# A change to a kernel

A Trainium2 kernel in Tile. Each change is traced through the code before it is run; then its result is given, and at the end why.

## The inputs

From the reference program:

~~~python
D_MODEL = 1024
BATCH = 1
SEQ = 256
DEPTH = 2
GRID_W = 64
CTX_LEN = 256
EPS = 1e-6
ROPE_BASE = 10000.0
ATTN_BLOCK = 128
A_HEADS = 4
A_DK = 128
A_DV = 128
A_WIDTH = A_HEADS * A_DK
HGRN_CHUNK = 16
B_HEADS = 4
B_HALF = 64
B_DV = 2 * B_HALF
B_WIDTH = B_HEADS * B_DV
EVEN_IN = 5 * A_WIDTH + 3 * B_WIDTH
C_HEADS = 16
C_KV_HEADS = 4
C_HEAD_DIM = 64
C_WINDOW = 128
ODD_IN = (C_HEADS + 2 * C_KV_HEADS) * C_HEAD_DIM
N_EXPERTS = 16
N_GROUPS = 4
EXPERTS_PER_GROUP = N_EXPERTS // N_GROUPS
TOP_K = 2
D_EXPERT = 1024
MOE_BLOCK = 128
N_EVEN = (DEPTH + 1) // 2
N_ODD = DEPTH // 2
F32 = jnp.float32
DEPTH_2 = 1
F_GROUP_W = 128
F_WIDTH = D_MODEL // 2
F_GROUPS = F_WIDTH // F_GROUP_W
D_INNER = (3 * D_MODEL) // 2
SSD_HEAD_DIM = 64
SSD_HEADS = D_INNER // SSD_HEAD_DIM
SSD_GROUPS = 4
D_STATE = 128
CONV_W = 3
CHUNK = 128
CONV_CH = D_INNER + 2 * SSD_GROUPS * D_STATE
N_BRANCH = 2
P_IN = F_WIDTH + D_INNER + CONV_CH + 2 * SSD_HEADS + N_BRANCH * D_MODEL
EC_FACTOR = 2
def setup_inputs(seed=0):
    out = dict(first_inputs(seed))
    for name, value in second_inputs(seed + 1).items():
        if name != "x":
            out[name + "_2"] = value
    return out
def setup_inputs(seed=0):
    import zlib
    import numpy as np
    out = dict(_drawn_inputs(seed))
    spreads = {}
    factors = {'hgrn_lb_logits': 3.872,
     'hgrn_onorm_g': 3.215,
     'swa_sink': 8.0,
     'norm_ffn_post_2': 4.029,
     'd_skip_2': 2.953}
    for name, (base, spread) in spreads.items():
        noise = np.random.default_rng([zlib.crc32(name.encode()), seed]).standard_normal(out[name].shape)
        drawn = base * np.exp(spread * noise) if base else spread * noise
        out[name] = __import__('jax').numpy.asarray(drawn.astype(out[name].dtype))
    for name, factor in factors.items():
        out[name] = (out[name] * factor).astype(out[name].dtype)
    return out
~~~

## The kernel

This version passes the check below. Parts that the changes do not touch are left out, as marked.

~~~python
import math
from contextlib import ExitStack
import concourse.bass as bass
import concourse.tile as tile
from concourse import mybir
F = mybir.dt.float32
FR = mybir.dt.float32r
BF = mybir.dt.bfloat16
I32 = mybir.dt.int32
U8 = mybir.dt.uint8
AF = mybir.ActivationFunctionType
OP = mybir.AluOpType
AX = mybir.AxisListType
D = 1024
KT = 8
# ... lines 16 to 18 left out
        self.off, self.n, self.parts = {}, 0, []
    def add(self, name, a):
        a = a.reshape(128, -1)
        self.off[name] = (self.n, a.shape[1])
        self.n += a.shape[1]
        self.parts.append(a)
    def array(self):
        import numpy as np
        return np.ascontiguousarray(np.concatenate(self.parts, axis=1).astype(np.float32, copy=False))
# ... lines 28 to 145 left out
def drive(g):
    while True:
        try:
            next(g)
        except StopIteration as e:
            return e.value
class Weights:
    def __init__(self, tiles, per):
        self.tiles, self.per = tiles, per
    def __call__(self, k, i, j):
        return self.tiles[k // self.per][:, k % self.per, i:j]
class Ahead:
    def __init__(self, k, W, seq):
        self.k, self.W, self.seq, self.w, self.next = k, W, list(seq), {}, None
    def prepare(self):
        self.next = None
        if self.seq and self.seq[0]:
            c0, n, m = self.seq[0]
            if c0 not in self.w:
                self.w = {c0: self.k.wcols(self.W, c0, n)}
            self.next = self.k.parts(self.w[c0], m)
    def take(self, h, n):
        while self.seq[0] is None:
            self.seq.pop(0)
        if self.next is None:
            self.prepare()
        p = self.k.proj3s(self.next, h, n)
        self.seq.pop(0)
        self.prepare()
        return p
class K:
    def __init__(self, tc, A, poff, coff, probe, stop):
# ... lines 178 to 184 stand in the diff
        return self.par[:, o:o + n]
    def C(self, name):
        if name == "ones":
            return self.ones
        for part, off in self.coff.items():
            if name in off:
                o, n = off[name]
                return self.cons[part][:, o:o + n]
    def load_const(self, part, tile, eng=None):
        n = sum(w for _, w in self.coff[part].values())
        (eng or self.nc.scalar).dma_start(tile[:, :n], self.A[part])
        self.cons[part] = tile
    def ps(self, n=512, name="ps"):
        t = self.psum.tile([128, 512], F, name="ps")
        return t[:, :n] if n != 512 else t
    def phase(self, n4, n3, n2, nw=0, keep=False):
        self.end_phase(keep)
        self.nphase += 1
        pool = lambda on, w, n, side: on.enter_context(
            self.tc.tile_pool(name=f"work{w}_{self.nphase}", bufs=n, side=side))
# ... lines 205 to 210 left out
        self.nring = nw
        if nw:
            self.nw = RING - 1
            self.extra = ExitStack()
            self.ring2 = pool(self.extra, 2048, nw, "right")
    def ring2_end(self):
        if self.nring:
            self.extra.close()
        self.nring = 0
    def end_phase(self, keep=False):
# ... lines 221 to 232 left out
    def u4(self, name="u4"):
        return self.big[1024].tile([128, 1024], F, tag="u4", name=name)
    def u3(self, name="u3"):
        return self.big[768].tile([128, 768], F, tag="u3", name=name)
    def u2(self, name="u2"):
        return self.big[512].tile([128, 512], F, tag="u2", name=name)
    def x4(self, name="x"):
        return self.xp.tile([128, 1024], F, tag="x", name=name)
    def sm(self, n, dt=F, name="sm"):
        w = 32 if n <= 32 else 64 if n <= 64 else 128
        return self.smalls[w].tile([128, n], dt, tag=f"s{w}", name=name)
    def keep(self, n, name, dt=F):
        return self.const.tile([128, n], dt, name=name)
    def mm(self, out, lhsT, rhs, start, stop):
        self.nc.tensor.matmul(out, lhsT, rhs, start=start, stop=stop)
    def tr(self, out, in_):
        self.nc.tensor.transpose(out, in_, self.C("id"))
    def copy(self, out, in_, eng=None):
        if eng is None:
            self.flip ^= 1
            eng = "v" if self.flip else "s"
        if eng == "v":
            self.nc.vector.tensor_copy(out, in_)
        else:
            self.nc.scalar.activation(out, in_, AF.Copy)
    def ts(self, out, a, s1, s2=None, op0=OP.mult, op1=None):
        if s2 is None:
            self.nc.vector.tensor_scalar(out, a, s1, None, op0=op0)
        else:
            self.nc.vector.tensor_scalar(out, a, s1, s2, op0=op0, op1=op1 or OP.add)
    def tt(self, out, a, b, op):
        self.nc.vector.tensor_tensor(out, a, b, op=op)
    def mul(self, out, a, b):
        self.tt(out, a, b, OP.mult)
    def add(self, out, a, b):
        self.tt(out, a, b, OP.add)
    def stt(self, out, a, s, b, op0, op1):
        self.nc.vector.scalar_tensor_tensor(out, a, s, b, op0=op0, op1=op1)
    def act(self, out, in_, f, **kw):
        self.nc.scalar.activation(out, in_, f, **kw)
    def wtile(self, k, n):
# ... lines 274 to 287 stand in the diff
    def wrows(self, src, r0=0, n=1024):
        tiles = []
        for j in range(n // 256):
            t = self.wtile(2, 1024)
            self.nc.sync.dma_start(t, src[r0 + 256 * j:r0 + 256 * j + 256].rearrange("(k p) n -> p k n", p=128))
            tiles.append(t)
        return Weights(tiles, 2)
# ... lines 295 to 301 stand in the diff
        self.ts(h, x, -0.5)
        i = self.sm(n, I32, name="rs_i")
        self.nc.vector.tensor_scalar(i, x.bitcast(I32), 1, None, op0=OP.logical_shift_right)
# ... lines 305 to 310 stand in the diff
            y2 = self.sm(n, name="rs_y")
            self.stt(y2, t, 1.5, y, OP.add, OP.mult)
            y = y2
        return y
    def rows(self, cols, nb, out_ps):
        for b in range(nb):
            self.tr(out_ps[:, b * 128:(b + 1) * 128], cols[:, b:b + 1].to_broadcast([128, 128]))
    def square(self, acc, views, j, nt, scale=None):
        s = self.u2(name="sq")
        n = 0
        for i, t in enumerate(views):
            o = s[:, n:n + t.shape[-1]]
            if scale is not None:
                self.act(o, t, AF.Square, scale=scale)
# ... lines 325 to 329 left out
        for b in range(n // 128):
            self.nc.tensor.matmul(acc[32 * b:32 * b + 32, 0:128], self.C("ones")[:, 0:32],
                                  s[:, b * 128:(b + 1) * 128], start=(j == 0), stop=(j == nt - 1),
                                  tile_position=(0, 32 * b))
    def sums(self, acc, nb):
        sb = self.sm(128, name="ssum")
        self.copy(sb[0:32 * nb], acc[0:32 * nb, 0:128])
        ms = self.ps(nb)
        self.mm(ms, sb[0:32 * nb], self.C("grp")[0:32 * nb, 0:nb], True, True)
        return ms
    def rms(self, *a):
        return drive(self.rms_steps(*a))
    def rms_steps(self, cols, width, acc=None):
        n = sum(t.shape[-1] for t in cols[0])
        if acc is None:
            acc = self.ps(128)
# ... lines 346 to 348 left out
        ms = self.sums(acc, n // 128)
# ... lines 350 to 352 left out
        rp = self.ps(n)
# ... lines 354 to 360 left out
        self.act(t, c, AF.Exp, scale=-1.0)
        self.ts(t, t, 1.0, op0=OP.add)
# ... lines 363 to 366 left out
        for _ in self.gemv_steps(*a):
# ... lines 368 to 392 left out
    def stat(self, nparts, rw=None, A=None, S=None, tile=None):
        st = {"n": nparts, "acc": self.ps(128)}
        if rw is not None:
            st.update(A=A, tok=[tile() for _ in range(2 * nparts)])
            ra = self.u2("rwA").rearrange("p (i k e) -> p i k e", i=2, k=KT)
            for i in range(nparts):
                self.mul(ra[:, i], rw, A[:, :, i:i + 1].to_broadcast([128, KT, 32]))
            p = self.ps(2)
            for kt in range(KT):
                self.mm(p[0:32], rw[:, kt, :], S[:, kt, :], kt == 0, kt == KT - 1)
            c = self.sm(2)
            self.copy(c[0:32], p[0:32], "v")
            p = self.ps(32)
            for i in range(nparts):
                self.mm(p[:, 16 * i:16 * i + 16], c[0:32, i:i + 1].to_broadcast([32, 128]), self.C("id")[0:32, 0:16],
                        True, True)
            cb = self.keep(32, "cb")
            self.copy(cb[:, :16 * nparts], p[:, :16 * nparts], "v")
            st.update(ra=ra, c=cb, raw=self.ps(256 * nparts))
        return st
    def stat_add(self, st, views, m):
        self.square(st["acc"], views, m, KT)
        if "raw" in st:
            g = 32 * (m % 4)
            for q, v in enumerate(views):
                self.nc.tensor.matmul(st["raw"][g:g + 32, 256 * q:256 * q + 256], st["ra"][:, q, m, :], v,
                                      start=(m < 4 and q == 0), stop=(m >= 4), tile_position=(0, g),
                                      skip_group_check=True)
            k = m % 4
            if k == 0:
                st["tp"] = [self.ps() for _ in st["tok"]]
            for q, v in enumerate(views):
                xa = self.u2("xa")[:, :256]
                self.act(xa, v, AF.Copy, scale=st["A"][:, m, q:q + 1])
                for b in range(2):
                    self.tr(st["tp"][2 * q + b][:, k * 128:k * 128 + 128], xa[:, b * 128:(b + 1) * 128])
# ... lines 429 to 441 stand in the diff
        self.copy(lt[:, :128 * nb], st["raw"], "s")
        p = self.ps(16 * nb)
        for b in range(nb):
            self.mm(p[:, b * 16:(b + 1) * 16], lt[:, b * 128:(b + 1) * 128], self.C("stk"), True, True)
        lg = self.sm(16 * nb, name="lg")
        l3 = lg.rearrange("p (b n) -> p b n", n=16)
        self.mul(l3, p.rearrange("p (b n) -> p b n", n=16), r.unsqueeze(2).to_broadcast([128, nb, 16]))
        l4 = lg.rearrange("p (q b n) -> p q b n", b=2, n=16)
        for q in range(st["n"]):
            self.add(l4[:, q], l4[:, q], st["c"][:, 16 * q:16 * q + 16].unsqueeze(1).to_broadcast([128, 2, 16]))
        return kr, lg
    def shift_rows(self, S, i):
        t = self.u4("srow")
        for j in range(2):
            p = self.ps()
            for k in range(4):
                self.tr(p[:, k * 128:(k + 1) * 128], S[:, 4 * j + k, i:i + 1].to_broadcast([128, 128]))
            self.copy(t[:, j * 512:(j + 1) * 512], p)
        return t
    def normmod(self, parts, A, S, rp=None):
        if rp is None:
            rp = self.rms(list(zip(*[X for X, _ in parts])), D)
# ... lines 464 to 466 left out
        for j in range(0, KT, per):
# ... lines 468 to 475 left out
    def first_norm(self, parts, cs, mod):
        acc = self.ps(128)
# ... lines 478 to 482 left out
        rp = self.ps()
# ... lines 484 to 489 left out
        for half in range(2):
# ... lines 491 to 511 left out
        return bass.AP(tensor=t.tensor, offset=t.offset + off, ap=[list(t.ap[0])] + [list(d) for d in dims])
# ... lines 513 to 531 left out
    def weave(self, *streams):
        live = [s if isinstance(s, tuple) else (s, 1) for s in streams]
        cond = {}
        while live:
            moved = False
            for s, n in list(live):
                for _ in range(n):
                    if cond.get(s) is not None and not cond[s]():
                        break
                    moved = True
                    try:
                        cond[s] = next(s)
                    except StopIteration:
                        live.remove((s, n))
                        break
            assert moved
    def even(self, hT, fill):
        W = self.A["even_w_in"][0]
# ... lines 550 to 552 left out
        w, got = {}, set()
# ... lines 554 to 609 left out
        def rotary(name, out, h):
            p = yield from unit(name, h)
            raw = self.u2("raw")
# ... lines 613 to 644 left out
        on = self.keep(1, "on_half")
# ... lines 646 to 669 left out
    def hgrn(self, h, FH, q, v, Y, on, have_v):
        nc = self.nc
        qc = 0.5 / math.sqrt(128.0)
        if True:
# ... lines 674 to 735 left out
            S = {}
# ... lines 737 to 767 left out
        rp = yield from self.rms_steps([[p]], 128)
        self.stt(y, y, g, rp, OP.mult, OP.mult)
    def rope_apply(self, out, raw, n=256):
        pr = self.ps(256)
        self.mm(pr, self.C("rot"), raw[:, :256], True, True)
        t = self.u2("rt")
        self.mul(t[:, :256], pr, self.C("sin"))
        self.mul(out[:, :256], raw[:, :256], self.C("cos"))
        self.add(out[:, :256], out[:, :256], t[:, :256])
# ... lines 777 to 782 left out
        nc.vector.tensor_reduce(ls, pr, axis=AX.X, op=OP.add)
# ... lines 784 to 794 left out
        mx, sm = self.sm(2), self.sm(2)
# ... lines 796 to 817 left out
        at = self.u2("at")
# ... lines 819 to 825 left out
    def out_proj(self, ws, YT, modT, gm, parts, st):
        n = 256 * len(parts)
        nxt = self.parts(ws[0], 0)
        for m in range(KT):
            p = self.proj3s(nxt, YT, n)
            if m < 7:
                nxt = self.parts(ws[(m + 1) // 4], (m + 1) % 4)
# ... lines 833 to 843 left out
        self.nc.vector.tensor_reduce(m, v, axis=AX.X, op=OP.max)
# ... lines 845 to 848 left out
        self.nc.vector.tensor_reduce(m2, eq, axis=AX.X, op=OP.max)
# ... lines 850 to 854 left out
        self.nc.vector.tensor_reduce(out, t, axis=AX.X, op=OP.add)
    def counts(self, M, nb, l):
# ... lines 857 to 861 left out
        pre = self.keep(n, f"pre{l}").rearrange("p (b n) -> p b n", n=16)
# ... lines 863 to 871 left out
    def route_steps(self, p, nb, l, after_counts=None):
# ... lines 873 to 876 left out
        self.act(aff, p, AF.Exp, scale=-1.0)
        self.ts(aff, aff, 1.0, op0=OP.add)
# ... lines 879 to 912 left out
        M = self.sm(n, BF, name="Mb").rearrange("p (b n) -> p b n", n=16)
        self.add(M, oh1, oh2)
        pre, cnt = self.counts(M, nb, l)
# ... lines 916 to 931 left out
    def moe0(self, htok, srow, st, parts, modT):
# ... lines 933 to 949 left out
        def routing():
            res["rt"] = yield from self.route_steps(lg, 4, 0, lanes)
        self.weave(routing(), tokens())
        rt, cnt, rest = res["rt"]
        e, r, wt = rt[:, 0:2], rt[:, 2:4], rt[:, 4:6]
        iota = self.C("iota")
        pt = self.ps(32)
        hits = self.u2("hits").bitcast(BF).rearrange("p (k b n) -> p k b n", k=2, b=4)
        for k in range(2):
            for b in range(4):
                self.ts(hits[:, k, b], iota, r[:, k, b:b + 1], op0=OP.is_equal)
# ... lines 961 to 966 left out
        def gather(x):
            xg = self.u4("xg")
            nc.gpsimd.indirect_dma_start(
                out=xg, out_offset=None, in_=h2d[0:512],
                in_offset=bass.IndirectOffsetOnAxis(ap=idx[:, x:x + 1], axis=0))
            return xg
        xg = [gather(0), gather(1)]
        rest()
# ... lines 975 to 989 stand in the diff
        def silu(x, pg):
            s[x] = self.u4("sg")
            for half, p in enumerate(pg):
                self.act(s[x][:, half * 512:(half + 1) * 512], p, AF.Silu)
        def times(x, pu):
            for half, p in enumerate(pu):
                c = slice(half * 512, (half + 1) * 512)
                self.mul(s[x][:, c], s[x][:, c], p)
# ... lines 998 to 1005 stand in the diff
                silu(x, pg)
                if py:
                    store(x - 1, py)
            def next_x(x=x):
                if x < 15:
# ... lines 1011 to 1017 stand in the diff
                xT = nxt["x"]
                pg = self.product(xT, self.wrows(Wg[x + 1]), {2: lambda: times(x, pu), 5: hidden})
# ... lines 1020 to 1049 stand in the diff
                             OP.mult, OP.add)
                    self.stat_add(st, [X[m + k]], m + k)
                yield None
        return finish
    def overflow(self, l, T, C, rt, cnt, ov, store_h, parts, modT):
        nc, tc, A = self.nc, self.tc, self.A
        nb, NB = T // 128, (T - C + 127) // 128
# ... lines 1057 to 1060 left out
        nc.vector.tensor_reduce(mi, cnt, axis=AX.X, op=OP.max)
        most = nc.values_load(mi[0:1, 0:1], min_val=0, max_val=T)
        with tc.If(most > C):
# ... lines 1064 to 1067 left out
            fd = self.dram.tile([T + 128, 1024], F, name=f"fd{l}")
            for b in range(nb + 1):
                nc.gpsimd.dma_start(fd[b * 128:(b + 1) * 128, :], z)
            otok = self.dram.tile([ns + 1024, 1], I32, name=f"otok{l}")
            ow = self.dram.tile([ns + 1024, 1], F, name=f"ow{l}")
            n = ns // 128 + 8
            pad = self.sm(1)
            self.ts(pad, self.C("lane")[:, 0:1], float(T), op0=OP.add)
# ... lines 1076 to 1080 left out
            tgt, tr = v(self.sm(2 * nb)), v(self.sm(2 * nb))
# ... lines 1082 to 1097 left out
            Wg, Wu, Wd = A["moe_w_gate"][l], A["moe_w_up"][l], A["moe_w_down"][l]
            ix, wx = self.keep(1, f"ix{l}", I32), self.keep(1, f"wx{l}")
            xg, hT = self.u4("xgo"), self.u4("hTo").rearrange("p (k n) -> p k n", k=8)
            xT = self.u4("xTo").rearrange("p (k n) -> p k n", k=8)
            wb = [self.u4("wo") for _ in range(2)]
            pb = [self.ps() for _ in range(4)]
            with tc.For_i(0, 16) as e:
                ne = nc.values_load(ci[0:1, bass.ds(e, 1)], min_val=0, max_val=T)
                for r in range(NB):
                    with tc.If(ne > C + 128 * r):
# ... lines 1108 to 1110 left out
                        nc.gpsimd.indirect_dma_start(out=xg, out_offset=None, in_=h2d,
                                                     in_offset=bass.IndirectOffsetOnAxis(ap=ix, axis=0))
# ... lines 1113 to 1141 left out
        X, i = part
# ... lines 1143 to 1150 left out
    def split(self, w, hi, lo):
        self.act(hi.bitcast(FR), w, AF.Copy)
        self.tt(lo.bitcast(FR), w, hi, OP.subtract)
# ... lines 1154 to 1165 left out
    def parts(self, w, m):
        hi, lo = (self.u4(t).rearrange("p (k n) -> p k n", k=8) for t in ("hi", "lo"))
        for j in range(2):
            self.split(w.tiles[j][:, :, m * 128:(m + 1) * 128], hi[:, 4 * j:4 * j + 4], lo[:, 4 * j:4 * j + 4])
        return hi, lo
    def proj3s(self, hl, h, n):
        hi, lo = hl
        p = self.ps(n)
        for kt in range(KT):
            for j, (a, x) in enumerate(((hi, h[0]), (hi, h[1]), (lo, h[0]))):
                self.mm(p, a[:, kt, :].bitcast(FR), x[kt][:, :n], kt == 0 and j == 0, kt == KT - 1 and j == 2)
        return p
    def rows_product(self, src, nk, x):
        acc = [self.ps() for _ in range(4)]
        for k in range(nk):
# ... lines 1181 to 1185 left out
            for m in range(8):
                c = slice(m * 128, (m + 1) * 128)
                o = acc[m // 2][:, (m % 2) * 256:(m % 2) * 256 + 256]
                for j, (a, b) in enumerate(((hi, h[0]), (hi, h[1]), (lo, h[0]))):
                    self.nc.tensor.matmul(o, a[:, c].bitcast(FR), b, start=(k == 0 and j == 0 and m % 2 == 0),
                                          stop=(k == nk - 1 and j == 2), skip_group_check=True)
            yield None
        return [acc[m // 2][:, (m % 2) * 256:(m % 2) * 256 + 256] for m in range(8)]
    def t8(self, x):
        hi, lo = (self.u4(n).rearrange("p (k n) -> p k n", k=8) for n in ("xh", "xl"))
        for j in range(2):
            p = self.ps()
            for k in range(4):
                self.tr(p[:, k * 128:(k + 1) * 128], x[:, (4 * j + k) * 128:(4 * j + k + 1) * 128])
            f = lambda t: t[:, 4 * j:4 * j + 4, :].rearrange("p k n -> p (k n)")
            self.split(p, f(hi), f(lo))
        return hi.bitcast(FR), lo.bitcast(FR)
    def product(self, x, w, inside={}):
        p = [self.ps() for _ in range(2)]
        for kt in range(KT):
            hi, lo = self.u4("hi"), self.u4("lo")
            self.split(w(kt, 0, 1024), hi, lo)
            if kt in inside:
                inside[kt]()
            for j, (s, m) in enumerate(((x[0], hi), (x[0], lo), (x[1], hi))):
                for half in range(2):
                    self.mm(p[half], s[:, kt, :], m[:, half * 512:(half + 1) * 512].bitcast(FR),
                            kt == 0 and j == 0, kt == KT - 1 and j == 2)
        return p
    def odd(self, hp, context, fill):
        nc, A = self.nc, self.A
        W = A["odd_w_qkv"][0]
        sk = self.P("sink")
# ... lines 1219 to 1251 stand in the diff
            if j % 2 == 0:
                q2[0] = self.u2("qo").rearrange("p (k n) -> p k n", k=2)
            q[j] = q2[0][:, j % 2, :]
            self.copy(q[j], p, "s")
            made.append(j)
        def other():
# ... lines 1258 to 1272 stand in the diff
                    k = self.u2("kd")
# ... lines 1274 to 1280 stand in the diff
                yield None
        def attend(i, b):
            r = slice(64 * i, 64 * i + 64)
            c = slice(b * 128, (b + 1) * 128)
            for j in range(8):
                yield lambda: j in got and len(v) == 4 and len(kd) == 4
                h = 2 * j + i
# ... lines 1288 to 1293 left out
                nc.vector.tensor_reduce(mx, s, axis=AX.X, op=OP.max)
# ... lines 1295 to 1297 left out
                self.act(Pm, s, AF.Exp, scale=0.125, bias=mx, accum_out=sm[:, 0:1])
# ... lines 1299 to 1306 left out
                for n in range(4):
                    self.tr(pt[:, n * 128:(n + 1) * 128], Pm[:, n * 128:(n + 1) * 128])
# ... lines 1309 to 1336 left out
    def experts(self, htok, shift, onehot, onehotw, G, Wg, Wu, Wd, fill):
        S, n = 128 // G, 1024 // G
        nj = n // 128
        acc = [self.ps() for _ in range(4)]
        xT, s = {}, {}
        def group(g):
            oh = onehot(g)
            xT[g] = self.u4("xTs").rearrange("p (k n) -> p k n", k=8)
            for j in range(2):
                p = self.ps()
                for k in range(4):
                    kt = 4 * j + k
# ... lines 1349 to 1366 left out
        def down(hT, w):
            py = self.ps(n)
# ... lines 1369 to 1376 left out
        def weights(x):
            ow = onehotw(x)
            p = self.ps(256)
            for b in range(2):
                self.tr(p[:, b * 128:(b + 1) * 128], ow[:, b * 128:(b + 1) * 128])
            t = self.u2("owT")
            self.copy(t[:, :256], p)
            return t
        silu(0, first(0, self.wrows(Wg[0])))
        last = None
        for x in range(16):
# ... lines 1388 to 1403 left out
            owT = weights(x)
            fill(x)
            last = down(hT, self.wrows(Wd[x])), owT
# ... lines 1407 to 1411 left out
    def moe1(self, st, shift, part, modT, fill):
        X = part[0]
# ... lines 1414 to 1418 left out
        e, r, wt = rt[:, 0:2], rt[:, 2:4], rt[:, 4:6]
        ov = self.keep(4, "ov1").rearrange("p (k b) -> p k b", k=2)
        self.ts(ov, r, 63.5, op0=OP.is_gt)
        pos = self.keep(4, "pos1").rearrange("p (k b) -> p k b", k=2)
        self.stt(pos, e, 64.0, r, OP.mult, OP.add)
        self.stt(pos, ov, -4096.0, pos, OP.mult, OP.add)
        slot = self.C("slot")
# ... lines 1426 to 1457 left out
        acc = self.experts(htok, shift, onehot, onehotw, 2, A["moe_w_gate"][1], A["moe_w_up"][1],
# ... lines 1459 to 1486 left out
        self.act(u, p, AF.Identity, scale=self.cw[:, 1, ch:ch + 1], bias=self.cb[:, ch:ch + 1])
# ... lines 1488 to 1512 left out
        for kt in range(KT):
# ... lines 1514 to 1523 left out
        self.ts(z, e, 2.0, op0=OP.add)
# ... lines 1525 to 1535 left out
        self.ts(v, v, 0.0, op0=OP.max)
# ... lines 1537 to 1576 left out
    def ctx2_steps(self, mod2):
        self.ssd_params()
        self.Hc = {}
        X = []
# ... lines 1581 to 1590 left out
        blk = lambda c0, n: [(c0, n * 128, m) for m in range(n)]
        U = Ahead(self, self.A["w_in_2"][0], blk(3584, 4) + sum((blk(2048 + 384 * g, 3) for g in range(4)), []))
# ... lines 1593 to 1609 left out
        W = A["w_in_2"][0]
        got, y, fb, tg = {}, [None] * 4, [], []
        blk = lambda c0, n: [(c0, n * 128, m) for m in range(n)]
        grp = lambda g: blk(2048 + 384 * g, 3) + blk(512 + 384 * g, 3)
        U = Ahead(self, W, blk(3584, 4) + blk(4096, 4) + grp(0) + grp(1) + blk(0, 4) + [None] + blk(4656, 4) +
                  blk(4656 + 512, 4) + grp(2) + grp(3) + blk(4656 + 1024, 4) + blk(4656 + 1536, 4))
# ... lines 1616 to 1707 left out
        parts = {}
# ... lines 1709 to 1720 left out
        rp = self.rms([[t] for t in y[0] + y[1] + y[2] + y[3]], 1536)
        for m in range(8):
            self.stt(tg[m], tg[m], 1.0, rp, OP.add, OP.mult)
        ps = drive(prod)
# ... lines 1725 to 1730 left out
        ps = drive(self.rows_product(A["w_out_2"][0], 8, merged))
        mix = []
        acc = self.ps(128)
# ... lines 1734 to 1765 left out
    def scan_group(self, g, got):
# ... lines 1767 to 1779 left out
        for d in range(2):
# ... lines 1781 to 1783 left out
            for h0 in (0, 3):
# ... lines 1785 to 1797 left out
                for b in range(2):
                    for j in range(3):
# ... lines 1800 to 1803 left out
                        nc.tensor.matmul(pd[pr // 2][64 * i:64 * i + 64, c:c + 128],
                                         xd[:, b, hl * 64:hl * 64 + 64], E[:, b, j],
                                         start=first[bank], stop=(d == 1), tile_position=(0, 64 * i),
                                         skip_group_check=True)
# ... lines 1808 to 1837 left out
    def post(self, X, mix, g, modT, gm, name, acc=None, st=None):
        rp = self.rms([[t] for t in mix], D, acc)
# ... lines 1840 to 1847 left out
    def moe2(self, st, shift):
# ... lines 1849 to 1852 left out
        nc.vector.tensor_reduce(mx, n3(p), axis=AX.X, op=OP.max)
# ... lines 1854 to 1857 left out
        nc.vector.tensor_reduce(s, aff, axis=AX.X, op=OP.add)
# ... lines 1859 to 1862 left out
            self.nc.tensor.transpose(pa[0:16, b * 128:(b + 1) * 128], aff[:, b, :], self.C("id"))
        at, wk = self.u2("eat")[0:16, 0:256], self.u2("ewk")[0:16, 0:256]
        self.copy(at, pa[0:16], "v")
        self.copy(wk, pa[0:16], "v")
        for _ in range(4):
# ... lines 1868 to 1875 left out
        M = self.sm(32, BF, name="Mb").rearrange("p (b n) -> p b n", n=16)
# ... lines 1877 to 1879 left out
        pre, _ = self.counts(M, 2, 2)
        self.ts(pre, pre, 64.0, op0=OP.add)
# ... lines 1882 to 1884 left out
        slot = self.C("slot32")
# ... lines 1886 to 1902 left out
    def run(self, stack):
        tc, nc, A = self.tc, self.nc, self.A
        pool = lambda n, b, **k: stack.enter_context(tc.tile_pool(name=n, bufs=b, **k))
        self.const = pool("const", 1)
        self.smalls = {w: pool(f"small{w}", b) for w, b in ((32, 24), (64, 10), (128, 4))}
        self.ring = pool("ring", RING)
        self.xp = pool("xp", 4)
        self.psum = pool("psum", 8, space=bass.MemoryType.PSUM)
        self.dram = pool("dram", 1, space=bass.MemoryType.DRAM)
# ... lines 1912 to 1914 left out
        parts = self.load_x()
# ... lines 1916 to 1924 left out
        if self.stop in ("mix2", "fin2"):
# ... lines 1926 to 1934 left out
            X = parts[0][0]
            return self.run2(X, mod2, self.normmod([(X, 0)], self.coef(mod2, self.P("norm_mix_pre"), 1, "a5"),
                                                   mod2[:, 0:8, :]))
        if self.stop in ("odd", "moe1"):
            self.gemv(A["ada_w"][1], cs, self.P("adab1"), mod1, range(12))
            return self.run1(parts)
        hT = self.first_norm(parts, cs, mod0)
        def fill(got):
            yield lambda: ("q", 3) in got
            yield from self.gemv_steps(A["ada_w"][0], cs, self.P("adab0"), mod0, range(4, 12))
            yield from self.gemv_steps(A["ada_w"][1], cs, self.P("adab1"), mod1, range(12))
        YT = self.even(hT, fill)
        ws = [self.wcols(A["even_w_out"][0], c) for c in (0, 512)]
        parts = self.load_x()
        a1, s1 = self.coef(mod0, self.P("nffn0"), 4, "a1"), mod0[:, 24:32, :]
        st = self.stat(2, self.router_w(A["router_w"]), a1, s1, self.u4)
# ... lines 1951 to 1959 left out
        finish = self.moe0(st["tok"], srow, st, parts, mod0)
        if self.stop == "moe0":
# ... lines 1962 to 1968 stand in the diff
        nc.sync.dma_start(t[:, 0:896], A["msk"])
        self.load_const("rope", self.u4("crope"), nc.sync)
        yield None
# ... lines 1972 to 1983 left out
        nc.vector.tensor_copy(self.idb, self.C("id"))
        self.bandb = self.keep(512, "bandb", BF).rearrange("p (b n) -> p b n", b=2)
        nc.vector.tensor_copy(self.bandb, self.C("band").rearrange("p (b n) -> p b n", b=2))
    def dump(self, parts):
# ... lines 1988 to 2019 stand in the diff
                yield None
        drive(part(0))
        hp = [[t[:, k].bitcast(FR) for t in x for k in range(2)] for x in h]
        YT = self.odd(hp, part(1), self.gemv_steps(A["w_mod_2"][0], cs2, self.P("adab2"), mod2, range(12)))
        ws = [self.wcols(A["odd_w_out"][0], c) for c in (0, 512)]
        one = parts[0:1]
        a3, s3 = self.coef(mod1, self.P("nffn1"), 4, "a3"), mod1[:, 24:32, :]
        st = self.stat(1, self.router_w(A["router_w"]), a3, s3, self.x4)
# ... lines 2028 to 2033 left out
        X = one[0][0]
# ... lines 2035 to 2038 left out
        acc = [self.ps(128) for _ in range(2)]
        for m in range(8):
            self.square(acc[0], [X[m]], m, 8)
            self.square(acc[1], [X[m]], m, 8, fng[:, m:m + 1])
        r1 = self.rsqrt(self.sums(acc[0], 2), 2, 1.0 / D)
        ms = self.sm(2)
        self.mul(ms, r1, r1)
        self.tt(ms, ms, self.sums(acc[1], 2), OP.mult)
        r2 = self.rsqrt(ms, 2, 1.0 / D)
        self.mul(r2, r2, r1)
        rp = self.ps()
# ... lines 2050 to 2059 left out
    def state_pool(self):
        self.end_phase()
        self.states = ExitStack()
        self.hp = self.states.enter_context(self.tc.tile_pool(name="states", bufs=4))
    def run2(self, X, mod2, hT):
        tc, nc, A = self.tc, self.nc, self.A
        one = [(X, 0)]
        mix, acc = self.mixer2(hT)
        a6, s6 = self.coef(mod2, self.P("norm_ffn_pre"), 4, "a6"), mod2[:, 24:32, :]
        st = self.stat(1, self.router_w(A["w_router_2"][0]), a6, s6, self.x4)
# ... lines 2070 to 2080 left out
        acc = self.moe2(st, s6)
# ... lines 2082 to 2091 left out
    def load_x(self):
        parts = []
        for q in range(2):
            X = []
            for j in range(0, KT, 4):
                t = self.x4("x").rearrange("p (k n) -> p k n", k=4)
                self.nc.sync.dma_start(t, self.A["xT"][j * 128:(j + 4) * 128, 256 * q:256 * q + 256]
                                       .rearrange("(k p) n -> p k n", p=128))
                X += [t[:, k, :] for k in range(4)]
            parts.append((X, q))
        return parts
def layouts(inp):
# ... lines 2104 to 2108 left out
    a["xT"] = np.ascontiguousarray(np.concatenate([np.asarray(inp["x"])[0], np.asarray(inp["ctx"])[0]], axis=0).T)
# ... lines 2110 to 2112 left out
    return a, p.off, {part: q.off for part, q in c.items()}
WEIGHTS = ["ada_w", "even_w_in", "even_w_out", "odd_w_qkv", "odd_w_out", "router_w", "moe_w_gate",
           "moe_w_up", "moe_w_down", "w_mod_2", "w_in_2", "w_fourier_2", "w_ssd_out_2", "w_out_2",
           "w_router_2", "w_e_gate_2", "w_e_up_2", "w_e_down_2"]
RING = 7
PACE = (1, 2)
FILL = (3, 5, 10, 2)
PHASES = {"even": (20, 0, 11), "moe0": (20, 0, 3, 2), "odd": (15, 0, 21), "moe1": (3, 0, 9, 7), "mix2": (13, 10, 4),
          "moe2": (2, 0, 11, 9)}
def body(tc, A, poff, coff, probe=None, stop=None):
    k = K(tc, A, poff, coff, probe, stop)
    with ExitStack() as stack:
        k.run(stack)
        k.end_states()
def kernel(**inputs):
    import numpy as _np
    import concourse.bacc as _bacc
    from concourse import mybir as _mybir
    from concourse.bass_utils import run_bass_kernel_spmd as _run
# ... lines 2132 to 2137 left out
    A["out"] = nc.dram_tensor("out_0_dram", (1024, 256), F, kind="ExternalOutput").ap()
# ... lines 2139 to 2141 left out
    got = r.results[0]["out_0_dram"]
    return _np.ascontiguousarray(got.T)[None]
~~~

## The check

Each version is built for the chip and then run in the instruction-level simulator with its race detector on. The run must end, and the outputs must be finite and agree with the reference within bounds. A version can fail by a data race, a semaphore race, a deadlock, NaN or inf, wrong values, a read of memory that it has not written, or a refusal by the build. The simulator fills memory that was never written with NaN and refuses most reads of bytes that still belong to an earlier tile. Tile gives a tile its slot at its first write; tiles of one tag take their slots in the order in which the code first writes them, while other ready work may be reordered; a deadlock over slots is found when the kernel is built. The race detector takes semaphore waits and drains, with what follows from them, as order. Queue order serves between TensorE's matmuls and transposes, except in the row-tile case below; on another engine it does not order a compute instruction's write after an earlier compute instruction's read, whatever the distance. It also counts as data races, when nothing orders them, two engines on one PSUM bank and 32-partition quadrant, reads included; two matmuls from different row tiles of one tiling mode into one bank and quadrant; and two Pool instructions in which different Q7 cores both read or both write the same 16 partitions, the cores being counted from each operand's start partition. A wait on an engine's compute instruction covers its earlier compute instructions. Most reads of SBUF or PSUM bytes last written under another tensor's name are refused, padding included.

## Change 1, to the kernel above

~~~diff
--- before.py
+++ after.py
@@ -178,7 +178,7 @@
         self.tc, self.nc, self.A = tc, tc.nc, A
         self.poff, self.coff = poff, coff
         self.probe, self.stop = probe, stop
-        self.nw = self.nring = self.late = 0
+        self.nw = self.nring = 0
         self.flip, self.work, self.right, self.states, self.nphase = 0, None, None, None, 0
     def P(self, name, shape=None):
         o, n = self.poff[name]
@@ -274,14 +274,11 @@
         self.nw = (self.nw + 1) % (RING + self.nring)
         pool = self.ring if self.nw < RING else self.ring2
         return pool.tile([128, k, n], F, tag="w", name="w")
-    def wqueue(self):
-        self.late -= 1
-        return self.nc.gpsimd if self.late >= 0 else self.nc.sync
     def wcols(self, src, c0, n=512):
         tiles = []
         for j in range(2):
             t = self.wtile(4, 512)
-            self.wqueue().dma_start(t[:, :, :n],
+            self.nc.sync.dma_start(t[:, :, :n],
                                    src[j * 512:(j + 1) * 512, c0:c0 + n].rearrange("(k p) n -> p k n", p=128))
             tiles.append(t)
         return Weights(tiles, 4)
@@ -295,7 +292,9 @@
     def put(self, name, ap):
         if self.probe and name in self.probe:
             self.nc.gpsimd.dma_start(self.probe[name], ap)
-    def rsqrt(self, ms, n, pre=1.0):
+    def rsqrt(self, *a):
+        return drive(self.rsqrt_steps(*a))
+    def rsqrt_steps(self, ms, n, pre=1.0):
         x = self.sm(n, name="rs_x")
         self.ts(x, ms, pre, 1e-6, OP.mult, OP.add)
         h = self.sm(n, name="rs_h")
@@ -305,6 +304,7 @@
         y = self.sm(n, name="rs_y")
         self.nc.vector.tensor_scalar(y.bitcast(I32), i, -1.0, 1597463007.0, op0=OP.mult, op1=OP.add)
         for _ in range(3):
+            yield None
             t = self.sm(n, name="rs_t")
             self.mul(t, y, y)
             self.mul(t, t, h)
@@ -429,13 +429,16 @@
             if k == 3:
                 for t, p in zip(st["tok"], st["tp"]):
                     self.copy(t[:, (m - 3) * 128:(m + 1) * 128], p)
+    def stat_steps(self, st):
+        nb = 2 * st["n"]
+        ms = self.sums(st["acc"], nb)
+        yield None
+        r = yield from self.rsqrt_steps(ms, nb, 1.0 / D)
+        st["rp"] = self.ps(128 * nb)
+        self.rows(r, nb, st["rp"])
     def stat_end(self, st):
         nb = 2 * st["n"]
         r = self.rsqrt(self.sums(st["acc"], nb), nb, 1.0 / D)
-        if "raw" not in st:
-            rp = self.ps(128 * nb)
-            self.rows(r, nb, rp)
-            return rp
         kr = self.keep(nb, "rtok")
         self.copy(kr, r, "v")
         lt = self.u2("lt")
@@ -975,15 +978,17 @@
         ov = self.keep(8, "ov0").rearrange("p (k b) -> p k b", k=2)
         self.ts(ov, r, 127.5, op0=OP.is_gt)
         self.overflow(0, 512, 128, rt, cnt, ov, lambda: h2d, parts, modT)
-        pos, nov = (self.sm(8).rearrange("p (k b) -> p k b", k=2) for _ in range(2))
+        last = 15 * 128
+        pos = self.keep(8, "pos0").rearrange("p (k b) -> p k b", k=2)
         self.stt(pos, e, 128.0, r, OP.mult, OP.add)
-        self.ts(nov, ov, -1.0, 1.0, OP.mult, OP.add)
-        self.mul(pos, pos, nov)
+        self.stt(pos, ov, 4096.0, pos, OP.mult, OP.add)
         posi = self.keep(8, "posi", I32).rearrange("p (k b) -> p k b", k=2)
-        self.copy(posi, pos, "v")
-        wm = self.keep(8, "wm0").rearrange("p (k b) -> p k b", k=2)
-        self.mul(wm, wt, nov)
-        yd = self.dram.tile([2048, 1024], F, name="yd")
+        self.ts(posi, pos, float(last), op0=OP.min)
+        self.ts(pos, pos, float(-last), op0=OP.add)
+        yd = self.dram.tile([last + 1, 1024], F, name="yd")
+        z = self.u4("z")
+        nc.vector.memset(z[0:1], 0.0)
+        nc.gpsimd.dma_start(yd[last:last + 1], z[0:1])
         Wg, Wu, Wd = A["moe_w_gate"][0], A["moe_w_up"][0], A["moe_w_down"][0]
         xT = self.t8(xg[0])
         s, pg = {}, self.product(xT, self.wrows(Wg[0]))
@@ -998,8 +1003,28 @@
         def store(x, py):
             y = self.u4("y")
             for half, p in enumerate(py):
-                self.copy(y[:, half * 512:(half + 1) * 512], p, "s")
-            nc.gpsimd.dma_start(yd[x * 128:(x + 1) * 128, :], y)
+                self.copy(y[:, half * 512:(half + 1) * 512], p, None if x == 15 else "s")
+            if x < 15:
+                nc.gpsimd.dma_start(yd[x * 128:(x + 1) * 128, :], y)
+            return y
+        ys, ow = {}, []
+        def collect():
+            for b in range(4):
+                for k in range(2):
+                    t = ys[b, k] = self.u4("yk")
+                    nc.gpsimd.indirect_dma_start(
+                        out=t, out_offset=None, in_=yd,
+                        in_offset=bass.IndirectOffsetOnAxis(ap=posi[:, k, b:b + 1], axis=0))
+        def weights():
+            p = self.ps()
+            for b in range(4):
+                o, u = self.sm(128), self.sm(128)
+                self.ts(o, iota, pos[:, 0, b:b + 1], wt[:, 0, b:b + 1], OP.is_equal, OP.mult)
+                self.ts(u, iota, pos[:, 1, b:b + 1], wt[:, 1, b:b + 1], OP.is_equal, OP.mult)
+                self.add(o, o, u)
+                self.tr(p[:, b * 128:(b + 1) * 128], o)
+            ow.append(self.u2("owT"))
+            self.copy(ow[0], p, "s")
         py, nxt = None, {}
         for x in range(16):
             def flush(x=x, pg=pg, py=py):
@@ -1011,7 +1036,7 @@
                     nxt["x"] = self.t8(xg[1])
                     if x < 14:
                         xg[1] = gather(x + 2)
-            pu = self.product(xT, self.wrows(Wu[x]), {2: flush, 5: next_x})
+            pu = self.product(xT, self.wrows(Wu[x]), {2: flush, 5: collect if x == 15 else next_x})
             def hidden(x=x):
                 nxt["h"] = self.t8(s.pop(x))
             if x < 15:
@@ -1020,30 +1045,27 @@
             else:
                 times(x, pu)
                 hidden()
-            py = self.product(nxt["h"], self.wrows(Wd[x]))
-        store(15, py)
-        self.late = 7
-        self.ring2_end()
-        ys = {}
-        for b in range(4):
-            w = self.wtile(2, 1024)
-            for k in range(2):
-                t = ys[b, k] = w[:, k]
-                nc.gpsimd.indirect_dma_start(
-                    out=t, out_offset=None, in_=yd,
-                    in_offset=bass.IndirectOffsetOnAxis(ap=posi[:, k, b:b + 1], axis=0))
+            py = self.product(nxt["h"], self.wrows(Wd[x]), {5: weights} if x == 14 else {})
+        y15 = store(15, py)
         def finish(q, st):
             X, i = parts[q]
+            c = slice(256 * q, 256 * q + 256)
+            ps = [self.ps() for _ in range(4)]
+            for m in range(KT):
+                self.nc.tensor.matmul(ps[m // 2][:, m % 2 * 256:m % 2 * 256 + 256], y15[:, m * 128:(m + 1) * 128],
+                                      ow[0][:, c], start=(m % 2 == 0), stop=False, skip_group_check=True)
+            yield None
             for b in (2 * q, 2 * q + 1):
-                self.act(ys[b, 0], ys[b, 0], AF.Copy, scale=wm[:, 0, b:b + 1])
-                self.stt(ys[b, 0], ys[b, 1], wm[:, 1, b:b + 1], ys[b, 0], OP.mult, OP.add)
+                self.act(ys[b, 0], ys[b, 0], AF.Copy, scale=wt[:, 0, b:b + 1])
+                self.stt(ys[b, 0], ys[b, 1], wt[:, 1, b:b + 1], ys[b, 0], OP.mult, OP.add)
                 yield None
             for m in range(0, KT, 2):
-                p = self.ps()
+                p = ps[m // 2]
                 for k in range(2):
                     for b in range(2):
-                        c = 256 * k + 128 * b
-                        self.tr(p[:, c:c + 128], ys[2 * q + b, 0][:, (m + k) * 128:(m + k + 1) * 128])
+                        self.nc.tensor.matmul(p[:, 256 * k + 128 * b:256 * k + 128 * b + 128],
+                                              ys[2 * q + b, 0][:, (m + k) * 128:(m + k + 1) * 128], self.C("id"),
+                                              start=False, stop=True, skip_group_check=True)
                 yield None
                 for k in range(2):
                     self.stt(X[m + k], p[:, 256 * k:256 * k + 256], modT[:, 40 + m + k, i:i + 1], X[m + k],
@@ -1219,33 +1241,35 @@
         kd, v, q, Y, po, got, raws, made, q2 = [], [], {}, {}, {}, set(), [], [], [None]
         def project():
             blk = lambda c0, n: [(c0, 512, m) for m in range(n)]
-            U = Ahead(self, W, blk(0, 4) + blk(1024, 2) + [None] + blk(512, 4))
-            for j in range(4):
-                query(j, U.take(hp, 256))
-                yield None
-            yield lambda: "ctx" in got
+            w = self.wcols(W, 1024)
+            wk = [self.parts(w, m) for m in range(2)]
+            wv = [[self.u4(n).rearrange("p (k n) -> p k n", k=4) for _ in range(2)] for n in ("wvh", "wvl")]
             for m in range(2):
-                p = U.take(hp, 512)
-                if m == 1:
-                    w = U.w[1024]
                 raws.append(self.u2("raw"))
-                self.copy(raws[m], p, "s")
-                yield None
-            wv = [[self.u4(n).rearrange("p (k n) -> p k n", k=4) for _ in range(2)] for n in ("wvh", "wvl")]
-            for j in range(2):
-                self.split(w.tiles[j][:, :, 256:512], wv[0][j], wv[1][j])
-            for b in range(4):
-                p = self.ps(256)
-                for kt in range(KT):
-                    for j, (x, u) in enumerate(((0, 0), (0, 1), (1, 0))):
-                        self.mm(p, hp[x][kt][:, b * 128:(b + 1) * 128], wv[u][kt // 4][:, kt % 4, :].bitcast(FR),
-                                kt == 0 and j == 0, kt == KT - 1 and j == 2)
-                if b % 2 == 0:
-                    t = self.u2("vo").rearrange("p (b n) -> p b n", b=2)
-                self.copy(t[:, b % 2, :], p, "s")
-                v.append(t[:, b % 2, :])
-                yield None
-            for j in range(4, 8):
+            U = Ahead(self, W, blk(0, 4) + blk(512, 4))
+            for i in range(2):
+                h = [[t[:, 256 * i:256 * i + 256] for t in x] for x in hp]
+                if i:
+                    yield lambda: "ctx" in got
+                for m in range(2):
+                    p = self.proj3s(wk[m], h, 256)
+                    self.copy(raws[m][:, 256 * i:256 * i + 256], p, "s")
+                    if m == 0 and i == 0:
+                        for j in range(2):
+                            self.split(w.tiles[j][:, :, 256:512], wv[0][j], wv[1][j])
+                    made.append(("k", m, i))
+                    yield None
+                t = self.u2("vo").rearrange("p (b n) -> p b n", b=2)
+                for b in range(2):
+                    p = self.ps(256)
+                    for kt in range(KT):
+                        for j, (x, u) in enumerate(((0, 0), (0, 1), (1, 0))):
+                            self.mm(p, h[x][kt][:, b * 128:(b + 1) * 128], wv[u][kt // 4][:, kt % 4, :].bitcast(FR),
+                                    kt == 0 and j == 0, kt == KT - 1 and j == 2)
+                    self.copy(t[:, b, :], p, "s")
+                    v.append(t[:, b, :])
+                    yield None
+            for j in range(8):
                 query(j, U.take(hp, 256))
                 yield None
         def query(j, p):
@@ -1258,15 +1282,12 @@
             yield from context
             got.add("ctx")
         def rotate():
-            for j in range(4):
-                yield lambda: j in made
-                self.rope_apply(q[j], q[j])
-                got.add(j)
-                yield None
             for m in range(2):
-                yield lambda: len(raws) > m
+                yield lambda: ("k", m, 0) in made
                 self.rope_apply(raws[m], raws[m])
                 yield None
+            for m in range(2):
+                yield lambda: ("k", m, 1) in made
                 for j in range(2):
                     p = self.ps()
                     self.mm(p, self.C("dup")[:, j * 128:(j + 1) * 128], raws[m], True, True)
@@ -1274,7 +1295,7 @@
                     self.copy(k, p)
                     kd.append(k)
                     yield None
-            for j in range(4, 8):
+            for j in range(8):
                 yield lambda: j in made
                 self.rope_apply(q[j], q[j])
                 got.add(j)
@@ -1962,7 +1983,11 @@
             for q in range(2):
                 drive(finish(q, self.stat(1)))
             return self.dump(parts)
-        self.run1(parts, finish)
+        st = [self.stat(1) for _ in range(2)]
+        drive(finish(0, st[0]))
+        self.weave(finish(1, st[1]), self.stat_steps(st[0]))
+        drive(self.stat_steps(st[1]))
+        self.run1(parts, [t["rp"] for t in st])
     def late_consts(self):
         nc, A = self.nc, self.A
         t = self.u4("cmask")
@@ -1988,32 +2013,26 @@
         for q, (X, i) in enumerate(parts):
             for m in range(8):
                 self.nc.gpsimd.dma_start(self.probe["x"][m][:, 256 * q:256 * q + 256], X[m])
-    def run1(self, parts, finish=None):
+    def run1(self, parts, rp=None):
         tc, nc, A = self.tc, self.nc, self.A
         self.phase(*PHASES["odd"])
         self.load_const("rope", self.u4("crope"))
         mod1 = self.mod1
         cs2 = self.silu_c("c2T")
         mod2 = self.keep(96, "mod2").rearrange("p (k i) -> p k i", i=2)
+        if rp is None:
+            rp = [self.rms([[t] for t in X], D) for X, _ in parts]
         A2 = self.coef(mod1, self.P("nmix1"), 1, "a2")
         h = [[self.u4(n).rearrange("p (k n) -> p k n", k=2) for _ in range(4)] for n in ("hh", "hl")]
         def part(q):
             X, i = parts[q]
-            st = self.stat(1)
-            if finish:
-                yield from finish(q, st)
-            else:
-                for m in range(KT):
-                    self.stat_add(st, [X[m]], m)
-            rp = self.stat_end(st)
-            yield None
             c = slice(256 * q, 256 * q + 256)
             for j in range(0, KT, 2):
                 t = self.u2("hn").rearrange("p (k n) -> p k n", k=2)
                 for k in range(2):
                     m = j + k
                     b = mod1[:, m, i:i + 1]
-                    self.stt(t[:, k], X[m], A2[:, m, i:i + 1], rp, OP.mult, OP.mult)
+                    self.stt(t[:, k], X[m], A2[:, m, i:i + 1], rp[q], OP.mult, OP.mult)
                     self.act(h[0][j // 2][:, k, c].bitcast(FR), t[:, k], AF.Identity, bias=b)
                     self.stt(h[1][j // 2][:, k, c].bitcast(FR), t[:, k], b, h[0][j // 2][:, k, c], OP.add,
                              OP.subtract)
~~~

### Trace

1. The diff, hunk by hunk.
 - `self.late` and `wqueue` go; `wcols` loads on `nc.sync`.
 - `rsqrt` becomes a driven generator, and `stat_steps` puts `st["rp"]` in PSUM (tag `ps`). `stat_end` loses its branch without "raw".
 - `moe0`: `pos` is kept, `posi` is clamped at 1920, `yd` has 1921 rows, and `z` (tag `u4`) is new.
 - `store` keeps expert 15's `y`. `collect` gathers 8 `u4` tiles. `weights` uses four pairs of `s128` tiles, one `ps` and one `u2`.
 - `ring2_end()` and the ring gathers go. `finish` accumulates into 4 `ps` tiles.
 - `project`: keys and values first, in halves, with `wk` (u4) and `wv` (u4). `rotate` is reordered.
 - `run` and `run1`: `finish` runs before the odd phase, and `rp` is passed in.

2. Queue change and rsqrt. `self.nc.sync.dma_start(t[:, :, :n], ...)` writes the same ring tile as before, and Tile sets its waits. `return drive(self.rsqrt_steps(*a))` returns `e.value`, which is `y`. The arithmetic is the same.

3. Does the clamped index select right rows? For expert 3, r=5, pos=389 and posi=389. For expert 15, r=7, pos=1927 and posi=1920, the zero row. With `ov`=1, 4096 is added, so posi=1920 and `pos` after the shift is at least 2176. `iota` is 128 wide, since `hits` is 512 fp32 words seen as 1024 bf16 over 2·4. It matches shifted `pos` only in 0..127, so only expert 15 without overflow matches. Both int32 and fp32 hold these numbers exactly.

4. Is all of `yd` written before `collect`? Rows 0..1791 come from stores 0..13. At x=15 `flush` runs at kt=2 and calls `store(14, py)`, filling 1792..1919; `collect` runs at kt=5. Row 1920 is written through `z[0:1]`, which the memset filled. The DRAM dependencies are traced by Tile. No unwritten row is left.

5. `weights` at x=14, kt=5. The two pointer scalars `pos[:, 0, b:b+1]` and `wt[:, 0, b:b+1]` should share a dtype, and `pos` is fp32; `rt` is made in lines left out, but `wt` was already multiplied into fp32 `wm`. PSUM at that point holds `pg` (2), `py` (2) and this `p` (1), so 5 of 8. `s128` needs two at a time out of 4 slots.

6. `u4` in moe0, 20 slots. Near the end there are yk 8, xT 2, h 2, s 1, y 2 and one hi/lo pair or two (2 to 4), at most 19. `z` dies after its DMA. This fits.

7. Accumulation in `finish`. For m=0, `start=True` clears the bank's bits (the Trainium skill's PSUM page: a zero region is the whole 2 KiB bank in the written quadrants) and writes columns 0:256. For m=1, `start=False` finds columns 256:512 clear and overwrites. The identity matmuls then find set bits and add. That is y15ᵀ·ow plus the transposed gathers. The four tiles have their own banks, and `stt` reads after the stop under Tile's bank dependencies. Numerically right.

8. PSUM in the weave. acc0, acc1, four of finish(1), `ms` and rp0 make 8 at the outside, and acc0 is read out before `ms` is written. No cycle is visible. The two `rp` banks stay into the odd phase; `part(q)` only reads them and takes no new PSUM, so `part(1)` can free its bank.

9. `ring2_end()` gone: the next `phase` calls `end_phase`, whose lines 221 to 232 are left out; whether it closes `extra` is not printed and carries no weight here.

10. `u4` in the odd phase. `PHASES["odd"]` is (15, 0, 21), so `phase(n4=15, ...)`, and `u4` draws from the 1024-wide pool. Does the new order of `project` fit? Live tiles:
 - `crope`: 1, read by `rope_apply` for the q heads at the end.
 - `h`: 4 `hh` and 4 `hl`, 8 in all, first written by `drive(part(0))` (j//2 runs 0..3) and read by the last q projections.
 - `wk = [self.parts(w, m) for m in range(2)]`: hi and lo, twice, 4. Both are read again at i=1 by `proj3s(wk[m], h, 256)`.
 - `wv`: two names times two, 4. It is first written at i=0, m=0 by `self.split(w.tiles[j][:, :, 256:512], wv[0][j], wv[1][j])` and read at i=0 and i=1.
 The sum is 1+8+4+4 = 17 against 15.

11. Cross-check against the passing code: `crope` 1, `h` 8 and `wv` 4 make 13; the pair of `U` 2 need not be live beside `wv`. There the key pairs of `Ahead` are consumed before the value tiles press on the pool, and the `None` in the sequence stops the next prepare. So 15 was enough, with two slots to spare.

12. Could reordering rescue 17? After `crope`, `h` and `wk`, 13 slots are taken. `wv[0][0]` and `wv[1][0]` take slots 14 and 15. `wv[0][1]` needs a release.
 - `h` is released only after the q projections, whose weight pairs are `u4` tiles first written after `wv` in the tag's order.
 - `crope` is read by `rope_apply(q[j], q[j])`, which needs those projections.
 - `wk[0]` and `wk[1]` are released by the i=1 key projections. These do not read `wv`, so could they run early? Their `p = self.ps(n)` has tag `ps`, and the tiles of that tag are first written in code order. The value tiles `p = self.ps(256)` for i=0, b=0,1 come before. Their chains start early but run over kt=0..7 with `wv[u][kt // 4]`; kt=4 needs `wv[.][1]`.

13. A correction to step 12: the first write of b=0's `p` uses kt=0 and only `wv[0][0]`, so it could happen, as could b=1's if matmuls of different chains were reordered. The i=1 projection might then get a bank. This needs the scheduler to take PE work from behind the stalled chain, and also `part(1)`'s work. The block at `wv[0][1]` otherwise stands. The split itself is traced in program order ahead of all of this and ahead of the i=1 reads whose completion it needs. A slot wait whose releasing reader comes later in the code is a slot deadlock if that reader cannot finish without that write, and whether the later readers can be pulled forward past kt=4 of an unfinished value chain is not traced here.

14. `rotate` and `attend`: `("k", m, 0) in made` gates the in-place rope of the tile whose upper half is written at i=1, on disjoint columns; `len(v) == 4` still gates attention. Those order correctly in themselves.

15. Weighing. The moe0 rewrite closes numerically and in space. The one demand above its supply is `u4` in the odd phase, 17 live tiles in 15 slots, with `PHASES` unchanged. The forecast is that the build finds the slot cycle at the second half of `wv`. What could undo it is only an unusual reordering of the key projections for i=1.

Verdict before the run: it deadlocks (chance of passing: 6 in 100).

### Result

The version deadlocked.

~~~text
DeadlockException: Deadlock detected!
Tile rw_20614 (needed by I-20615, InstMemset from kernel.py::842) is waiting for a slot of tag 'rw' (without tag= or offset=, a tile's tag is its name) of pool 'const' (bufs=1); all of that tag's slots are held by rw_12694.
Tile wvh_10724 (needed by I-10757, InstActivation from kernel.py::272) is waiting for a slot of tag 'u4' of pool 'work1024_3' (bufs=15); all of that tag's slots are held by crope_10652, hh_10664, hh_10665, hh_10666, hh_10667, hi_10711, hi_10717, hl_10668, hl_10669, hl_10670, hl_10671, lo_10712, lo_10718, wvh_10723, wvl_10725.
Tile w_11299 (needed by I-11300, InstDMACopy from kernel.py::281) is waiting for a slot of tag 'w' (without tag= or offset=, a tile's tag is its name) of pool 'ring' (bufs=7); all of that tag's slots are held by w_10709, w_10943, w_10945, w_11072, w_11074, w_11151, w_11153.
If the tiles on a line above must be live at the same time, raise bufs= for their tag or give some of them another tag.
  line 2158, in kernel: with tile.TileContext(nc) as tc:
~~~

## Trying a fix

Steps 10 and 12 found it: `wvh_10724`, the second `wvh` half, needs a sixteenth `u4` slot of 15, while the holders include both key pairs `hi_10711`, `lo_10712`, `hi_10717`, `lo_10718`, kept by `wk`. Splitting each pair at its use keeps one live; the `rw` and `w` waits likely follow.

~~~diff
--- before.py
+++ after.py
@@ -1243,5 +1243,4 @@
             blk = lambda c0, n: [(c0, 512, m) for m in range(n)]
             w = self.wcols(W, 1024)
-            wk = [self.parts(w, m) for m in range(2)]
             wv = [[self.u4(n).rearrange("p (k n) -> p k n", k=4) for _ in range(2)] for n in ("wvh", "wvl")]
             for m in range(2):
@@ -1253,5 +1252,5 @@
                     yield lambda: "ctx" in got
                 for m in range(2):
-                    p = self.proj3s(wk[m], h, 256)
+                    p = self.proj3s(self.parts(w, m), h, 256)
                     self.copy(raws[m][:, 256 * i:256 * i + 256], p, "s")
                     if m == 0 and i == 0:
~~~

After the first pair come `crope` 1, `h` 8, the pair 2 and `wv` 4: exactly 15. Every later pair waits only for a projection that stands earlier in the code, and the query pairs follow the last read of `wv`. The new cost is two `ring` tiles of 7 held until the second halves are split, which leaves five for the woven stream. Unseen `u2` or PSUM demand in attention, or a race that the deadlock hid, is the remaining risk. Chance of passing: 80 in 100.

The patched version passed the check.

The run confirms that the count closes, that the `ring` and `rw` waits fell away with it, and that the attention demand left out of view fits; nothing was run on a chip. The patch cures the fault for the check. It keeps the new order of keys and values, and gives up reuse: each key pair is split twice, and both `w` tiles stay in `ring` until the i=1 splits.

## Why change 1 failed

Tiles of one tag are first written in code order, so each first write beyond `bufs` needs a release by uses of an earlier tile that do not themselves wait for that write. Before the change `U.take(hp, 512)` read each key pair once over both halves, before `wv` was written, and `[None]` stopped the next prepare. So no key pair had to be live beside `wv`, and the set was 13.

On a chip. The build stops while the instructions are being ordered, so no program exists and nothing reaches a chip.

The trace in hindsight. The forecast was right. Steps 10 and 12 decided it, and step 11 rightly gives 13 for the version before the change.

Step 13 left open whether the i=1 key products could be pulled forward; the result settles that they were not. Its order argument was partly a guess about the scheduler. Step 5 leaned on left-out lines for the dtype of `wt`, and step 9 on those of `end_phase`. The moe0 lines of steps 3 to 8 stand unchanged in the patched version, which passed as a whole; no run tested them alone.

To carry over. When a change keeps tiles live for longer, as for a second pass, count every tile of that tag live together against the tag's `bufs`. For each first write beyond that number, check that the uses that free its slot can all finish without waiting for that write, directly or through the slots of another tag. Uses that stand earlier in the code are the plain case; later ones need their own argument.
